# Placement of the per-head constant reload (rotation biases, gains, sinks, decays) in the retention/attention round schedule of the second block

A Trainium2 kernel in raw Bass, reviewed for correctness before it was run.

## The reference

~~~python
import jax, jax.numpy as jnp
from jax import lax
import numpy as np
D_MODEL = 1024
BATCH = 1
SEQ = 512
DEPTH = 1
GDN_HEADS = 8
GDN_DK = 128
GDN_DV = 128
GDN_CONV = 4
GDN_CHUNK = 64
FOX_HEADS = 8
FOX_DH = 128
FOX_BLOCK = 128
D_FF = 4 * D_MODEL
EPS = 1e-6
GDN_QK_W = GDN_HEADS * GDN_DK
GDN_V_W = GDN_HEADS * GDN_DV
FOX_W = FOX_HEADS * FOX_DH
IN_SPLITS = (GDN_QK_W, GDN_QK_W, GDN_V_W, GDN_V_W, GDN_HEADS, GDN_HEADS,
             FOX_W, FOX_W, FOX_W, FOX_HEADS, D_MODEL, D_MODEL)
N_IN = sum(IN_SPLITS)
def rmsnorm(x, g):
    xf = x.astype(jnp.float32)
    y = xf * lax.rsqrt(jnp.mean(xf * xf, axis=-1, keepdims=True) + EPS)
    return (y * g.astype(jnp.float32)).astype(x.dtype)
def l2norm(x):
    xf = x.astype(jnp.float32)
    return xf * lax.rsqrt(jnp.sum(xf * xf, axis=-1, keepdims=True) + EPS)
def to_heads(x, n_heads):
    b, t, w = x.shape
    return x.reshape(b, t, n_heads, w // n_heads).transpose(0, 2, 1, 3)
def causal_depthwise_conv(x, w):
    k_width = w.shape[0]
    t = x.shape[1]
    xp = jnp.pad(x, ((0, 0), (k_width - 1, 0), (0, 0)))
    y = xp[:, 0:t] * w[0]
    for i in range(1, k_width):
        y = y + xp[:, i:i + t] * w[i]
    return y
def gated_delta_rule_chunked(q, k, v, g, beta):
    b, h, t, dk = q.shape
    dv = v.shape[-1]
    c = GDN_CHUNK
    n = t // c
    q = q.reshape(b, h, n, c, dk)
    k = k.reshape(b, h, n, c, dk)
    v = v.reshape(b, h, n, c, dv)
    g = g.reshape(b, h, n, c)
    beta = beta.reshape(b, h, n, c)
    G = jnp.cumsum(g, axis=-1)
    diff = G[..., :, None] - G[..., None, :]
    tri_incl = jnp.tril(jnp.ones((c, c), dtype=bool))
    tri_strict = jnp.tril(jnp.ones((c, c), dtype=bool), -1)
    decay = jnp.where(tri_incl, jnp.exp(jnp.where(tri_incl, diff, 0.0)), 0.0)
    kk = jnp.einsum('bhncd,bhnsd->bhncs', k, k)
    a_mat = jnp.where(tri_strict, beta[..., None] * kk * decay, 0.0)
    eye = jnp.eye(c, dtype=jnp.float32)
    rhs = jnp.concatenate([v * beta[..., None], k * (beta * jnp.exp(G))[..., None]], axis=-1)
    a_full = jnp.broadcast_to(a_mat + eye, (b, h, n, c, c))
    sol = lax.linalg.triangular_solve(a_full, rhs, left_side=True, lower=True,
                                      unit_diagonal=True)
    value, k_cum = sol[..., :dv], sol[..., dv:]
    attn_intra = jnp.einsum('bhncd,bhnsd->bhncs', q, k) * decay
    q_dec = q * jnp.exp(G)[..., None]
    g_last = G[..., -1:]
    k_dec = k * jnp.exp(g_last - G)[..., None]
    chunk_decay = jnp.exp(g_last[..., 0])
    def step(s, inp):
        value_c, kcum_c, attn_c, qdec_c, kdec_c, dec_c = inp
        v_new = value_c - jnp.einsum('bhcd,bhde->bhce', kcum_c, s)
        o = (jnp.einsum('bhcd,bhde->bhce', qdec_c, s)
             + jnp.einsum('bhcs,bhse->bhce', attn_c, v_new))
        s = s * dec_c[..., None, None] + jnp.einsum('bhcd,bhce->bhde', kdec_c, v_new)
        return s, o
    xs = tuple(jnp.moveaxis(a, 2, 0) for a in (value, k_cum, attn_intra, q_dec, k_dec, chunk_decay))
    s0 = jnp.zeros((b, h, dk, dv), jnp.float32)
    _, o = lax.scan(step, s0, xs)
    return jnp.moveaxis(o, 0, 2).reshape(b, h, t, dv)
def forgetting_attention(q, k, v, log_f):
    t = q.shape[2]
    cum = jnp.cumsum(log_f, axis=-1)
    scale = FOX_DH ** -0.5
    outs = []
    for i in range(t // FOX_BLOCK):
        q0 = i * FOX_BLOCK
        q1 = q0 + FOX_BLOCK
        s = (jnp.einsum('bhqd,bhkd->bhqk', q[:, :, q0:q1], k[:, :, :q1]) * scale
             + cum[:, :, q0:q1, None] - cum[:, :, None, :q1])
        mask = (q0 + jnp.arange(FOX_BLOCK))[:, None] >= jnp.arange(q1)[None, :]
        p = jax.nn.softmax(jnp.where(mask, s, -jnp.inf), axis=-1)
        outs.append(jnp.einsum('bhqk,bhkd->bhqd', p, v[:, :, :q1]))
    return jnp.concatenate(outs, axis=2)
def first_inputs(seed: int = 0) -> dict:
    key = jax.random.key(seed)
    ks = jax.random.split(key, 20)
    f32 = jnp.float32
    def nrm(k, shape, fan_in):
        return jax.random.normal(k, shape, f32) * (fan_in ** -0.5)
    def gain(k, shape):
        return 1.0 + 0.02 * jax.random.normal(k, shape, f32)
    dt = jnp.exp(jax.random.uniform(ks[5], (DEPTH, GDN_HEADS), f32,
                                    minval=float(np.log(1e-3)), maxval=float(np.log(1e-1))))
    return {
        "x": jax.random.normal(ks[0], (BATCH, SEQ, D_MODEL), f32),
        "norm_mix_g": gain(ks[1], (DEPTH, D_MODEL)),
        "w_in": nrm(ks[2], (DEPTH, D_MODEL, N_IN), D_MODEL),
        "gdn_conv_w": nrm(ks[3], (DEPTH, GDN_CONV, 2 * GDN_QK_W + GDN_V_W), GDN_CONV),
        "gdn_a_log": jnp.log(jax.random.uniform(ks[4], (DEPTH, GDN_HEADS), f32, minval=1.0, maxval=16.0)),
        "gdn_dt_bias": dt + jnp.log(-jnp.expm1(-dt)),
        "gdn_norm_g": gain(ks[6], (DEPTH, GDN_DV)),
        "fox_q_norm_g": gain(ks[7], (DEPTH, FOX_DH)),
        "fox_k_norm_g": gain(ks[8], (DEPTH, FOX_DH)),
        "fox_f_bias": jax.random.uniform(ks[9], (DEPTH, FOX_HEADS), f32, minval=2.0, maxval=6.0),
        "w_proj_gdn": nrm(ks[10], (DEPTH, GDN_V_W, D_MODEL), GDN_V_W),
        "w_proj_fox": nrm(ks[11], (DEPTH, FOX_W, D_MODEL), FOX_W),
        "w_out": nrm(ks[12], (DEPTH, D_MODEL, D_MODEL), D_MODEL),
        "norm_mlp_g": gain(ks[13], (DEPTH, D_MODEL)),
        "w_up": nrm(ks[14], (DEPTH, D_MODEL, D_FF), D_MODEL),
        "w_down": nrm(ks[15], (DEPTH, D_FF, D_MODEL), D_FF),
    }
def first_block(x, norm_mix_g, w_in, gdn_conv_w, gdn_a_log, gdn_dt_bias, gdn_norm_g,
              fox_q_norm_g, fox_k_norm_g, fox_f_bias, w_proj_gdn, w_proj_fox, w_out,
              norm_mlp_g, w_up, w_down):
    f32 = jnp.float32
    b, t, _ = x.shape
    split_idx = [int(i) for i in np.cumsum(IN_SPLITS)[:-1]]
    for l in range(DEPTH):
        u = rmsnorm(x, norm_mix_g[l])
        proj = u @ w_in[l]
        (gq, gk, gv, gz, ga, gb, fq, fk, fv, ff, gate_a, gate_b) = jnp.split(proj, split_idx, axis=-1)
        qkv = jax.nn.silu(causal_depthwise_conv(jnp.concatenate([gq, gk, gv], axis=-1), gdn_conv_w[l]))
        cq, ck, cv = jnp.split(qkv, [GDN_QK_W, 2 * GDN_QK_W], axis=-1)
        qh = l2norm(to_heads(cq, GDN_HEADS)) * (GDN_DK ** -0.5)
        kh = l2norm(to_heads(ck, GDN_HEADS))
        vh = to_heads(cv, GDN_HEADS).astype(f32)
        beta = jax.nn.sigmoid(gb.astype(f32)).transpose(0, 2, 1)
        g = (-jnp.exp(gdn_a_log[l].astype(f32))
             * jax.nn.softplus(ga.astype(f32) + gdn_dt_bias[l].astype(f32))).transpose(0, 2, 1)
        o_a = gated_delta_rule_chunked(qh, kh, vh, g, beta).transpose(0, 2, 1, 3)
        z = gz.reshape(b, t, GDN_HEADS, GDN_DV).astype(f32)
        o_a = rmsnorm(o_a, gdn_norm_g[l]) * jax.nn.silu(z)
        y_a = o_a.reshape(b, t, GDN_V_W).astype(x.dtype) @ w_proj_gdn[l]
        fqh = rmsnorm(to_heads(fq, FOX_HEADS), fox_q_norm_g[l]).astype(f32)
        fkh = rmsnorm(to_heads(fk, FOX_HEADS), fox_k_norm_g[l]).astype(f32)
        fvh = to_heads(fv, FOX_HEADS).astype(f32)
        log_f = jax.nn.log_sigmoid(ff.astype(f32) + fox_f_bias[l].astype(f32)).transpose(0, 2, 1)
        o_b = forgetting_attention(fqh, fkh, fvh, log_f).transpose(0, 2, 1, 3)
        y_b = o_b.reshape(b, t, FOX_W).astype(x.dtype) @ w_proj_fox[l]
        merged = jax.nn.sigmoid(gate_a) * y_a + jax.nn.sigmoid(gate_b) * y_b
        h = x + merged @ w_out[l]
        hn = rmsnorm(h, norm_mlp_g[l])
        x = h + jnp.square(jax.nn.relu(hn @ w_up[l])) @ w_down[l]
    return x
RET_HEADS = 4
RET_QK_DIM = 128
RET_V_DIM = 256
RET_CHUNK = 128
ATTN_Q_HEADS = 16
ATTN_KV_HEADS = 2
ATTN_HEAD_DIM = 64
WINDOW = 128
ATTN_BLOCK = 128
D_FF_2 = -(-8 * D_MODEL // (3 * 256)) * 256
ROPE_THETA = 10000.0
RET_QK = RET_HEADS * RET_QK_DIM
RET_V = RET_HEADS * RET_V_DIM
ATTN_Q = ATTN_Q_HEADS * ATTN_HEAD_DIM
ATTN_KV = ATTN_KV_HEADS * ATTN_HEAD_DIM
SPLITS = [RET_QK, RET_QK, RET_V, RET_V, ATTN_Q, ATTN_KV, ATTN_KV, D_MODEL, D_MODEL]
D_IN = sum(SPLITS)
SPLIT_IDX = [int(v) for v in np.cumsum(SPLITS)[:-1]]
def rms_norm(x, g):
    xf = x.astype(jnp.float32)
    y = xf * lax.rsqrt(jnp.mean(xf * xf, axis=-1, keepdims=True) + EPS)
    return (y * g.astype(jnp.float32)).astype(x.dtype)
def rotary(x, pos):
    d = x.shape[-1]
    half = d // 2
    inv_freq = ROPE_THETA ** (-jnp.arange(half, dtype=jnp.float32) / half)
    ang = pos.astype(jnp.float32)[:, None] * inv_freq[None, :]
    cos = jnp.cos(ang)[None, :, None, :]
    sin = jnp.sin(ang)[None, :, None, :]
    xf = x.astype(jnp.float32)
    x1, x2 = xf[..., :half], xf[..., half:]
    out = jnp.concatenate([x1 * cos - x2 * sin, x2 * cos + x1 * sin], axis=-1)
    return out.astype(x.dtype)
def retention_chunkwise(q, k, v):
    B, S, H, dk = q.shape
    dv = v.shape[-1]
    C = RET_CHUNK
    N = S // C
    log_gamma = jnp.log1p(-jnp.exp2(-5.0 - jnp.arange(H, dtype=jnp.float32)))
    idx = jnp.arange(C, dtype=jnp.float32)
    rel = idx[:, None] - idx[None, :]
    intra_decay = jnp.where(rel[None] >= 0,
                            jnp.exp(log_gamma[:, None, None] * jnp.maximum(rel, 0.0)[None]), 0.0)
    q_decay = jnp.exp(log_gamma[:, None] * (idx + 1.0))[None, :, :, None]
    k_decay = jnp.exp(log_gamma[:, None] * (C - 1.0 - idx))[None, :, :, None]
    chunk_decay = jnp.exp(log_gamma * C)[None, :, None, None]
    qf = q.astype(jnp.float32) * (dk ** -0.5)
    kf = k.astype(jnp.float32)
    vf = v.astype(jnp.float32)
    to_chunks = lambda t: t.reshape(B, N, C, H, t.shape[-1]).transpose(1, 0, 3, 2, 4)
    qc, kc, vc = to_chunks(qf), to_chunks(kf), to_chunks(vf)
    def step(state, inp):
        qn, kn, vn = inp
        scores = jnp.einsum('bhcd,bhsd->bhcs', qn, kn) * intra_decay
        inner = jnp.einsum('bhcs,bhse->bhce', scores, vn)
        cross = jnp.einsum('bhcd,bhde->bhce', qn, state) * q_decay
        new_state = state * chunk_decay + jnp.einsum('bhsd,bhse->bhde', kn * k_decay, vn)
        return new_state, inner + cross
    state0 = jnp.zeros((B, H, dk, dv), jnp.float32)
    _, out = lax.scan(step, state0, (qc, kc, vc))
    return out.transpose(1, 0, 3, 2, 4).reshape(B, S, H, dv)
def head_group_norm(y, g):
    B, S, H, dv = y.shape
    mu = jnp.mean(y, axis=-1, keepdims=True)
    yc = y - mu
    var = jnp.mean(yc * yc, axis=-1, keepdims=True)
    yn = (yc * lax.rsqrt(var + EPS)).reshape(B, S, H * dv)
    return yn * g.astype(jnp.float32)
def sliding_window_sink_attention(q, k, v, sinks):
    B, S, Hq, d = q.shape
    Hkv = k.shape[2]
    G = Hq // Hkv
    C = ATTN_BLOCK
    N = S // C
    qb = q.reshape(B, N, C, Hkv, G, d)
    pad = ((0, 0), (C, 0), (0, 0), (0, 0))
    kp = jnp.pad(k, pad).reshape(B, N + 1, C, Hkv, d)
    vp = jnp.pad(v, pad).reshape(B, N + 1, C, Hkv, d)
    kb = jnp.concatenate([kp[:, :-1], kp[:, 1:]], axis=2)
    vb = jnp.concatenate([vp[:, :-1], vp[:, 1:]], axis=2)
    scores = jnp.einsum('bnqhgd,bnkhd->bnhgqk', qb, kb).astype(jnp.float32) * (d ** -0.5)
    qi = jnp.arange(C)[:, None]
    kj = jnp.arange(2 * C)[None, :]
    rel = C + qi - kj
    key_pos = jnp.arange(N)[:, None, None] * C + kj[None] - C
    mask = (rel[None] >= 0) & (rel[None] < WINDOW) & (key_pos >= 0)
    scores = jnp.where(mask[None, :, None, None], scores, -1e30)
    sink = sinks.astype(jnp.float32).reshape(1, 1, Hkv, G, 1, 1)
    m = jnp.maximum(jnp.max(scores, axis=-1, keepdims=True), sink)
    e = jnp.exp(scores - m)
    probs = e / (jnp.sum(e, axis=-1, keepdims=True) + jnp.exp(sink - m))
    out = jnp.einsum('bnhgqk,bnkhd->bnqhgd', probs.astype(v.dtype), vb)
    return out.reshape(B, S, Hq, d)
def second_inputs(seed: int = 0) -> dict:
    key = jax.random.key(seed)
    ks = jax.random.split(key, 16)
    nrm = lambda k, shape, fan_in: jax.random.normal(k, shape, jnp.float32) * (fan_in ** -0.5)
    gain = lambda k, shape: 1.0 + 0.02 * jax.random.normal(k, shape, jnp.float32)
    return {
        "x": jax.random.normal(ks[0], (BATCH, SEQ, D_MODEL), jnp.float32),
        "ln1_g": gain(ks[1], (DEPTH, D_MODEL)),
        "w_in": nrm(ks[2], (DEPTH, D_MODEL, D_IN), D_MODEL),
        "b_in": 0.02 * jax.random.normal(ks[3], (DEPTH, D_IN), jnp.float32),
        "ret_norm_g": gain(ks[4], (DEPTH, RET_V)),
        "w_ret_out": nrm(ks[5], (DEPTH, RET_V, D_MODEL), RET_V),
        "attn_sinks": 0.5 * jax.random.normal(ks[6], (DEPTH, ATTN_Q_HEADS), jnp.float32),
        "w_attn_out": nrm(ks[7], (DEPTH, ATTN_Q, D_MODEL), ATTN_Q),
        "w_out": nrm(ks[8], (DEPTH, D_MODEL, D_MODEL), D_MODEL),
        "ln2_g": gain(ks[9], (DEPTH, D_MODEL)),
        "w_ffn_gate": nrm(ks[10], (DEPTH, D_MODEL, D_FF_2), D_MODEL),
        "w_ffn_up": nrm(ks[11], (DEPTH, D_MODEL, D_FF_2), D_MODEL),
        "w_ffn_down": nrm(ks[12], (DEPTH, D_FF_2, D_MODEL), D_FF_2),
        "lnf_g": gain(ks[13], (D_MODEL,)),
    }
def second_block(x, ln1_g, w_in, b_in, ret_norm_g, w_ret_out, attn_sinks, w_attn_out, w_out,
              ln2_g, w_ffn_gate, w_ffn_up, w_ffn_down, lnf_g):
    B, S, _ = x.shape
    pos = jnp.arange(S, dtype=jnp.int32)
    for l in range(DEPTH):
        h = rms_norm(x, ln1_g[l])
        proj = h @ w_in[l] + b_in[l]
        rq, rk, rv, rg, aq, ak, av, gate_a, gate_b = jnp.split(proj, SPLIT_IDX, axis=-1)
        rq = rotary(rq.reshape(B, S, RET_HEADS, RET_QK_DIM), pos)
        rk = rotary(rk.reshape(B, S, RET_HEADS, RET_QK_DIM), pos)
        ry = retention_chunkwise(rq, rk, rv.reshape(B, S, RET_HEADS, RET_V_DIM))
        ry = head_group_norm(ry, ret_norm_g[l]).astype(x.dtype)
        branch_a = (jax.nn.silu(rg) * ry) @ w_ret_out[l]
        aq = rotary(aq.reshape(B, S, ATTN_Q_HEADS, ATTN_HEAD_DIM), pos)
        ak = rotary(ak.reshape(B, S, ATTN_KV_HEADS, ATTN_HEAD_DIM), pos)
        ay = sliding_window_sink_attention(aq, ak, av.reshape(B, S, ATTN_KV_HEADS, ATTN_HEAD_DIM),
                                           attn_sinks[l])
        branch_b = ay.reshape(B, S, ATTN_Q) @ w_attn_out[l]
        merged = jax.nn.sigmoid(gate_a) * branch_a + jax.nn.sigmoid(gate_b) * branch_b
        x = x + merged @ w_out[l]
        h2 = rms_norm(x, ln2_g[l])
        x = x + (jax.nn.silu(h2 @ w_ffn_gate[l]) * (h2 @ w_ffn_up[l])) @ w_ffn_down[l]
    return rms_norm(x, lnf_g)
def setup_inputs(seed=0):
    out = dict(first_inputs(seed))
    for name, value in second_inputs(seed + 1).items():
        if name != "x":
            out[name + "_2"] = value
    return out
def reference(
    x, norm_mix_g, w_in, gdn_conv_w, gdn_a_log, gdn_dt_bias, gdn_norm_g, fox_q_norm_g,
    fox_k_norm_g, fox_f_bias, w_proj_gdn, w_proj_fox, w_out, norm_mlp_g, w_up, w_down, ln1_g_2,
    w_in_2, b_in_2, ret_norm_g_2, w_ret_out_2, attn_sinks_2, w_attn_out_2, w_out_2, ln2_g_2,
    w_ffn_gate_2, w_ffn_up_2, w_ffn_down_2, lnf_g_2,
):
    x = first_block(
        x, norm_mix_g, w_in, gdn_conv_w, gdn_a_log, gdn_dt_bias, gdn_norm_g, fox_q_norm_g,
        fox_k_norm_g, fox_f_bias, w_proj_gdn, w_proj_fox, w_out, norm_mlp_g, w_up, w_down,
    )
    return second_block(
        x, ln1_g_2, w_in_2, b_in_2, ret_norm_g_2, w_ret_out_2, attn_sinks_2, w_attn_out_2,
        w_out_2, ln2_g_2, w_ffn_gate_2, w_ffn_up_2, w_ffn_down_2, lnf_g_2,
    )
_drawn_inputs = setup_inputs
def setup_inputs(seed=0):
    import zlib
    import numpy as np
    out = dict(_drawn_inputs(seed))
    spreads = {}
    factors = {'norm_mix_g': 3.9,
     'gdn_norm_g': 7.448,
     'fox_q_norm_g': 8.0,
     'fox_k_norm_g': 8.0,
     'norm_mlp_g': 2.804,
     'ln1_g_2': 5.96,
     'b_in_2': 3.689,
     'ret_norm_g_2': 24.643,
     'attn_sinks_2': 200.0,
     'ln2_g_2': 17.281,
     'lnf_g_2': 21.591}
    for name, (base, spread) in spreads.items():
        noise = np.random.default_rng([zlib.crc32(name.encode()), seed]).standard_normal(out[name].shape)
        drawn = base * np.exp(spread * noise) if base else spread * noise
        out[name] = __import__('jax').numpy.asarray(drawn.astype(out[name].dtype))
    for name, factor in factors.items():
        out[name] = (out[name] * factor).astype(out[name].dtype)
    return out
~~~

## The kernel before

This version passed the check below.

Parts that the change does not touch are left out, as marked.

~~~python
from contextlib import ExitStack
import numpy as np
import concourse.bass as bass
from concourse import mybir
from concourse.alu_op_type import AluOpType as ALU
ACT = mybir.ActivationFunctionType
AX = mybir.AxisListType
F32 = mybir.dt.float32
F32R = mybir.dt.float32r
P = 128
T = 512
NT = T // P
D = 1024
KT = D // P
EPS = 1e-6
HEADS = 8
LEVELS = 7
HB = 64
HW = NT * HB
SCALE = float(P) ** -0.5
SLOTS = 4
DVE_STEPS, LATE_STEPS = 26, 10
LEAD = 2
AHEAD = 2
AHEAD2 = 4
RET_HEADS = 4
# ... lines 27 to 96 left out
def program(nc, dram, out):
# ... lines 98 to 112 left out
    h_store = nc.dram_tensor("residual_store", (P, KT * T), F32, kind="Internal").ap()
# ... lines 114 to 116 left out
    with ExitStack() as ctx:
# ... lines 118 to 123 left out
        BASE, LIMIT = 16 * KiB + 256, 207 * KiB
        ctx.enter_context(nc.sbuf_tensor("arena", [P, (128 + LIMIT) // 4], F32))
# ... lines 126 to 165 left out
        ps = [ctx.enter_context(nc.psum_tensor(f"bank{n}", [P, T], F32)) for n in range(8)]
# ... lines 167 to 169 left out
        def sem(name):
            if name not in sems:
                sems[name] = ctx.enter_context(nc.semaphore(name))
# ... lines 173 to 218 left out
        Q_G, Q_LF, Q_LFPREV, Q_GCUM, Q_BETA, Q_EG, Q_EGL, Q_LFC = range(8)
        NQ = 8
# ... lines 221 to 231 left out
        S_Q, S_FQ, S_K, S_FK = range(4)
        ssc, rsc, root = head("ssc", [P, 3, NT]), head("rsc", [P, 3, NT]), head("root_powers", [P, 3, NT])
        R_K, R_FQ, R_FK = range(3)
        cols = head("cols", [P, 4, NT])
        C_W, C_NW, C_RFQ, C_VB = range(4)
# ... lines 237 to 269 left out
        ORDER = """gr cr fvt s0.0 dif s0.1 colb fr bd s0.2 eg fk s0.3 kk th3 s0.4 S0 s0.5 z0 s0.6 xt sl3 E0 s0.7 dm qk s1.0 Y1
                   e0 s1.1 tv P0 s1.2 vp s1.3 s1.4 X1 kpd T0 S1 s1.5 E1 s1.6 Y2 qd P1 s1.7 O0 s2.0 X2 e1 T1 S2 s2.1
                   E2 cv0.0 s2.2 Y3 O1 s2.3 cv0.1 P2 X3 s2.4 cv0.2 s2.5 Y4 T2 s2.6 S3 cv0.3 s2.7 X4 E3 s3.0 e2 O2 s3.1 Y5
                   th0 P3 s3.2 cv1.0 s3.3 X5 T3 cv1.1 s3.4 sl0 s3.5 Y6 O3 cv1.2 s3.6 tq s3.7 X6 cv1.3 s4.0 e3 s4.1 vk
                   th1 s4.2 s4.3 r0 sl1 s4.4 r1 tfq s4.5 v1 cv2.0 s4.6 s4.7 r2 tk s5.0 v2 e4 s5.1 cv2.1 s5.2 r3 tfk
                   s5.3 v3 cv2.2 s5.4 osq cv2.3 s5.5 s5.6 s5.7 on th2 s6.0 e5 s6.1 ot sl2 s6.2 oa s6.3 cola s6.4 colh
                   s6.5 s6.6 s6.7 e6""".split()
        LATE = {"cv0.0", "cv0.1", "cv0.2", "cv0.3", "cv1.0", "cv1.1", "cv1.2", "cv1.3", "cv2.0", "cv2.1", "cv2.2",
                "cv2.3", "th0", "th1", "th2", "sl0", "sl1", "sl2", "tq", "tfq", "tk", "tfk", "cola", "colh"}
# ... lines 279 to 293 left out
        FIRST = [t for t in ORDER if is_slab(t) or is_evac(t) or t in LATE]
# ... lines 295 to 316 left out
        HEAD_BANK = [0, 1, 0, 1, 0, 1, 0]
# ... lines 318 to 537 left out
        MLP_PARTS = 4
# ... lines 539 to 548 left out
                for j in range(16):
                    if j < 2 and not first:
                        pe.wait_ge(sem("h_part"), 8 * i + j - 1)
                    elif 2 <= j < 10:
                        pe.wait_ge(sem("relu"), 8 * i + j - 1)
                    elif j >= 10:
                        pe.wait_ge(sem("h_new"), KT + j - 9) if is_last(i) else \
                            pe.wait_ge(sem("h_part"), 8 * i + j - 9)
                    if j < 8:
                        if first and j == 0:
                            pe.wait_ge(sem("h_new"), KT)
                        for k in range(KT):
                            products_and_norm(pe, ph_mlp, i, j, k, bank_slab[j % 2][:], 1)
                        continue
                    for k in range(KT):
                        if j == 8:
                            pe.wait_ge(sem("hid_lo"), 8 * i + k + 1)
                        slab_products(pe, ph_mlp, i, j, bank_slab[j % 2][:], y_hi, y_lo, ks=(k,))
            mlp_parts(pe, part)
        def mlp_act(act):
            def part(i):
                for j in range(16):
                    split_hi(act, ph_mlp, i, j + LEAD)
                    if 1 <= j <= 8:
                        hidden(i, j - 1)
                    if isinstance(i, int) and i == MLP_PARTS - 1 and j >= 9:
                        part_hi(act, 2, j - 9)
                        norm_act_square(act, 2, j - 9)
            def hidden(i, t):
                act.wait_ge(sem("relu"), 8 * i + t + 1)
                act.activation(tmp[2 + t % 2][:], tmp[t % 2][:], ACT.Square).then_inc(sem("hid_sq"), 1)
                act.wait_ge(sem("hid_sq"), 8 * i + t + 1)
                act.copy(y_hi[:, t, :], tmp[2 + t % 2][:]).then_inc(sem("hid_hi"), 1)
            mlp_parts(act, part)
            part_hi(act, 2, KT - 1)
            norm_act_square(act, 2, KT - 1)
        def mlp_pool(pool):
            def part(i):
                for j in range(16):
                    split_lo(pool, ph_mlp, i, j + LEAD)
                    if is_last(i) and j >= 9:
                        norm_pool_add(pool, 2, j - 9)
            mlp_parts(pool, part)
            norm_pool_add(pool, 2, KT - 1)
            norm_pool_scale(pool, 2)
        def mlp_dve(dve):
            def part(i):
                for j in range(16):
                    if 1 <= j <= 8:
                        t = j - 1
                        dve.wait_ge(sem("hid_hi"), 8 * i + t + 1)
                        dve.tensor_tensor(y_lo[:, t, :], tmp[2 + t % 2][:], y_hi[:, t, :].bitcast(F32), ALU.subtract)\
                            .then_inc(sem("hid_lo"), 1)
                    dve.wait_ge(s_used, ph_mlp.index(i, j) + 1)
                    if j < 8:
                        if j >= 2:
                            dve.wait_ge(sem("hid_sq"), 8 * i + j - 1)
                        dve.scalar_tensor_tensor(out=tmp[j % 2][:], in0=bank_slab[j % 2][:], scalar=0.0, in1=r_row[:],
                                                 op0=ALU.max, op1=ALU.mult).then_inc(sem("relu"), 1)
                    else:
                        residual_add(dve, bank_slab[j % 2], j - 8, count=is_last(i))
                    if is_last(i) and j >= 9:
                        part_lo(dve, 2, j - 9)
            mlp_parts(dve, part)
            part_lo(dve, 2, KT - 1)
            norm_dve(dve, 2)
            norm_dve_row(dve, 2)
        tab = Bump(152 * KiB, 176 * KiB)
        cos_r, sin_r, cos_a, sin_a = [tab(n, [P, T]) for n in ("cos_ret", "sin_ret", "cos_att", "sin_att")]
        decay_t = tab("ret_decay_t", [P, RET_HEADS, P])
        q_decay = tab("ret_q_decay", [P, RET_HEADS, P])
        band = tab("band_mask", [P, 2, P])
        small2 = Bump(small.at, LIMIT)
        k_decay = small2("ret_k_decay", [P, RET_HEADS, 2])
        bias_cols = small2("bias_cols", [P, 2, 2 + 8 * RET_HEADS])
        bias_gate = small2("bias_gate", [P, 2 * KT])
        ret_gain = small2("ret_gain", [P, RET_HEADS, 2])
        sink_cols = small2("sink_cols", [P, RET_HEADS, 4])
        hb = small2("round_bias", [P, 8])
        hq = small2("turn_bias", [P, 2, 8])
        hg, hd, hs = [small2(n, [P, w]) for n, w in (("round_gain", 2), ("round_decay", 2), ("round_sinks", 4))]
        gn_stats, gn_mv = small2("gn_stats", [P, NT, 6]), small2("gn_mean_var", [P, NT, 2])
        gsc, grs = small2("gn_ms", [P, NT]), small2("gn_rs", [P, NT])
        nm2, ls2, es2 = [small2(n, [P, 2, NT]) for n in ("att_neg_max", "att_sum", "att_sink")]
        rd2 = small2("att_inv", [P, NT, 2])
        TAB2 = [("cos_r", cos_r), ("sin_r", sin_r), ("cos_a", cos_a), ("sin_a", sin_a), ("decay_t", decay_t),
                ("q_decay", q_decay), ("band", band), ("k_decay", k_decay), ("bias_cols", bias_cols),
                ("bias_gate", bias_gate), ("ret_gain", ret_gain), ("sink_cols", sink_cols)]
        N_TAB2 = len(TAB2)
        w2 = Bump(112 * KiB, 152 * KiB)
        r_q, r_k = w2("ret_q_raw", [P, T]), w2("ret_k_raw", [P, T])
        r_v = [w2(f"ret_v_raw{n}", [P, T]) for n in range(2)]
        r_g = [w2(f"ret_g_raw{n}", [P, T]) for n in range(2)]
        a_q = [w2(f"att_q{n}", [P, T]) for n in range(2)]
        yt_at = w2.at
        q_r, k_r = w2("ret_q", [P, T]), w2("ret_k", [P, T])
        y_tok = at("ret_y_tok", [P, NT, 2 * P], yt_at)
        kdec2, v_tok = w2("ret_k_dec", [P, T]), w2("ret_v_tok", [P, NT, 2 * P])
        sc_t, q_dec2 = w2("ret_scores_t", [P, T]), w2("ret_q_dec", [P, T])
        pt2 = w2("att_probs_t", [P, NT, 2 * P])
        lg = [w2("att_logits0", [P, NT, 2 * P]), tab("att_logits1", [P, NT, 2 * P])]
        st2 = [tab(f"ret_state{n}", [P, 2 * P]) for n in range(3)]
        sw, k_cur = tab("att_q_swapped", [P, T]), tab("att_k", [P, T])
        kv_dup = at("att_kv_dup", [P, 2, T], 192 * KiB)
        av_tok = small2("att_v_tok", [P, NT, P])
        gn_th = [sc_t, q_dec2]
        R_DEST = [r_q, r_k, r_v[0], r_v[1], a_q[0], a_q[1], r_g[0], r_g[1]]
        ORDER2 = """rb L0 s0.0 tv s0.1 lg0 s0.2 s0.3 E0 tk s0.4 lg1 s0.5 sc s0.6 E1 s0.7 s1.0 e0 qd s1.1 s1.2 T0 M0 s1.3 swa1
                    s1.4 O0 s1.5 T1 M1 s1.6 ra1 s1.7 O1 s2.0 e1 s2.1 on0 s2.2 s2.3 L1 s2.4 ot0 s2.5 lg2 s2.6 ev0 s2.7 E2
                    s3.0 e2 lg3 sp0 s3.1 s3.2 sp1 s3.3 E3 s3.4 sp2 s3.5 T2 M2 s3.6 s3.7 ro tg s4.0 e3 O2 s4.1 T3 M3 bn
                    s4.2 sg s4.3 s4.4 O3 s4.5 nm s4.6 on1 s4.7 s5.0 ty s5.1 ot1 s5.2 ev1 yo s5.3 e4 s5.4 swan s5.5 s5.6
                    s5.7 s6.0 e5 ran swqn s6.1 s6.2 rbn s6.3 s6.4 rqn swkn s6.5 s6.6 s6.7 s7.0 e6 s7.1 rkn s7.2 s7.3
                    s7.4 s7.5 s7.6 s7.7 e7""".split()
        NEXT2 = ["swan", "ran", "rbn", "swqn", "rqn", "swkn", "rkn"]
        LAST2 = [tok for tok in ORDER2 if tok not in NEXT2]
        FIRST2 = []
        for j in range(ph_kv.n):
            FIRST2 += [f"s{j}.0"] + ([f"e{j - 1}"] if j else []) + [f"s{j}.{t}" for t in range(1, KT)]
        FIRST2.insert(FIRST2.index("s2.4"), "kva")
        FIRST2.insert(FIRST2.index("s3.4"), "kvr")
        FIRST2.insert(FIRST2.index("s4.6"), "kvb")
        FIRST2.append(f"e{ph_kv.n - 1}")
        for tok, place in zip(("rbn", "swqn", "swkn", "rqn", "rkn", "swan", "ran"),
                              ("s5.6", "s6.2", "s6.4", "s6.6", "s7.2", "s8.2", "s8.6")):
            FIRST2.insert(FIRST2.index(place), tok)
        def ret_rounds(eng, per_round):
            per_round(FIRST2, ph_kv, 0, None)
            with eng.Fori(0, RET_HEADS - 1) as i:
                per_round(ORDER2, ph_ret, i, i)
            per_round(LAST2, ph_gates2, 0, RET_HEADS - 1)
        L_BANKS = [(bC, bD), (bE, bF)]
        def ret_pe(pe, tiles, transposes):
            def per_round(tokens, ph, i, c):
                def slab(j, t):
                    if t == 0:
                        q = ph.index(i, j) - ph_kv.first
                        if not (isinstance(q, int) and q < 2):
                            pe.wait_ge(sem("taken2"), q - 1)
                        else:
                            pe.wait_ge(sem("h_new"), 2 * KT)
                    products_and_norm(pe, ph, i, j, t, bank_slab[j % 2][:], 2 if ph is ph_kv else None)
                def kva():
                    pe.wait_ge(sem("taken2"), 2)
                    transposes(bD, k_r).then_inc(sem("kv_ps"), 1)
                def tv():
                    pe.wait_ge(sem("taken2"), 8 * c + 6)
                    pe.wait_ge(sem("att_out"), 2 * c + 1)
                    transposes(bA, r_v[0]).then_inc(sem("tv2_ps"), 1)
                    transposes(bB, r_v[1]).then_inc(sem("tv2_ps"), 1)
                def tk():
                    pe.wait_ge(sem("rot"), 2 * c + 2)
                    pe.wait_ge(sem("v_tok"), 2 * c + 1)
                    transposes(bA, k_r).then_inc(sem("tk2_ps"), 1)
                def sc():
                    pe.wait_ge(sem("v_tok"), 2 * c + 2)
                    tiles(bB, k_r, q_r).then_inc(sem("sc_ps"), 1)
                def sp(n):
                    if n == 0:
                        pe.wait_ge(sem("kdec2"), c + 1)
                        pe.wait_ge(sem("lg"), 4 * c + 3)
                    if n == 2:
                        pe.wait_ge(sem("state2"), 3 * c + 1)
                    pe.matmul((bC, bD, bC)[n][:, 0:2 * P], kdec2[:, n * P:(n + 1) * P], v_tok[:, n, :],
                              start=True, stop=True).then_inc(sem("sp_ps"), 1)
                def ro():
                    pe.wait_ge(sem("sc_t"), c + 1)
                    pe.wait_ge(sem("q_dec2"), c + 1)
                    pe.wait_ge(sem("state2"), 3 * c + 3)
                    for n in range(NT):
                        q = slice(n * P, (n + 1) * P)
                        out_ = (bC, bD)[n // 2][:, (n % 2) * 2 * P:(n % 2 + 1) * 2 * P]
                        mm = pe.matmul(out_, sc_t[:, q], v_tok[:, n, :], start=True, stop=n == 0)
                        if n > 0:
                            mm = pe.matmul(out_, q_dec2[:, q], st2[n - 1][:], start=False, stop=True)
                        if n % 2:
                            mm.then_inc(sem("ro_ps"), 1)
                def ty():
                    pe.wait_ge(sem("y_norm"), c + 1)
                    for e, bank in enumerate((bC, bD)):
                        for n in range(NT):
                            mm = pe.transpose(bank[:, n * P:(n + 1) * P], y_tok[:, n, e * P:(e + 1) * P], ident[:])
                        mm.then_inc(sem("ty_ps"), 1)
                def logits(a_):
                    if a_ == 0:
                        pe.wait_ge(sem("kv_cur"), c + 2)
                    else:
                        pe.wait_ge(sem("lg"), 4 * c + 2)
                        pe.wait_ge(sem("pt2"), 2 * (4 * c + 2))
                    pe.wait_ge(sem("rot_a"), 2 * c + a_ + 1)
                    pe.sem_inc(sem("logits_begun"), 1)
                    for b in range(NT):
                        at_, k0 = 2 * P * (b % 2), max(b - 1, 0) * P
                        for u in range(2):
                            half = slice(64 * u, 64 * u + 64)
                            mm = pe.matmul(L_BANKS[u][b // 2][:, at_ + (P if b == 0 else 0):at_ + 2 * P],
                                           a_q[a_][half, b * P:(b + 1) * P], k_cur[half, k0:(b + 1) * P],
                                           start=True, stop=True)
                            if b == NT - 1:
                                mm.then_inc(sem("lg_ps"), 1)
                def probs_t(u):
                    pe.wait_ge(sem("exp2"), 4 * c + u + 1)
                    if u % 2 == 0:
                        pe.wait_ge(sem("lg"), 4 * c + u + 2)
                    else:
                        pe.wait_ge(sem("pt2"), 2 * (4 * c + u))
                    for b in range(NT):
                        for w in range(1 if b == 0 else 0, 2):
                            mm = pe.transpose((bE, bF)[b // 2][:, (2 * (b % 2) + w) * P:(2 * (b % 2) + w + 1) * P],
                                              lg[u % 2][:, b, w * P:(w + 1) * P], ident[:])
                        if b % 2:
                            mm.then_inc(sem("pt2_ps"), 1)
                def outs(u):
                    if u == 0:
                        pe.wait_ge(sem("kdec2"), c + 1)
                    if u == 2:
                        pe.wait_ge(sem("att_scaled"), 2 * c + 1)
                    pe.wait_ge(sem("pt2"), 2 * (4 * c + u + 1))
                    v_heads = av_tok[:].rearrange("p n (v d) -> p v n d", v=2)
                    for b in range(NT):
                        cols_ = slice((2 * b + u % 2) * 64, (2 * b + u % 2 + 1) * 64)
                        for w in range(1 if b == 0 else 0, 2):
                            val = v_heads[:, bass.ds(c // 2, 1), b - 1 + w, :].rearrange("p a d -> p (a d)")
# ... lines 771 to 773 left out
                def ot(a_):
# ... lines 775 to 779 left out
                    transposes(bB, a_out).then_inc(sem("att_t_ps"), 1)
                stages = {"kva": kva, "tv": tv, "tk": tk, "sc": sc, "ro": ro, "ty": ty}
                for n in range(3):
                    stages[f"sp{n}"] = lambda n=n: sp(n)
# ... lines 784 to 791 left out
        def ret_act(act):
# ... lines 793 to 797 left out
            def per_round(tokens, ph, i, c):
# ... lines 799 to 813 left out
                def swa1():
                    act.wait_ge(sem("rot_a"), 2 * c + 1)
                    swap(sw, a_q[1], 32).then_inc(sem("swap_a"), 1)
                def swan():
                    act.wait_ge(sem("taken2"), 8 * to + 7)
                    swap(sw, a_q[0], 32).then_inc(sem("swap_a"), 1)
                    act.copy(k_cur[:], kv_dup[:, bass.ds(to // 2, 1), :].rearrange("p a t -> p (a t)"))\
                        .then_inc(sem("kv_cur"), 1)
                def swrn(n):
                    act.wait_ge(sem("taken2"), 8 * to + 3 + n)
                    swap((sc_t, q_dec2)[n], (r_q, r_k)[n], 64).then_inc(sem("swap_r"), 1)
                def tv():
                    for e, bank in enumerate((bA, bB)):
                        act.wait_ge(sem("tv2_ps"), 2 * c + e + 1)
                        act.copy(v_tok[:, :, e * P:(e + 1) * P], c4(bank[:])).then_inc(sem("v_tok"), 1)
                def tk():
                    act.wait_ge(sem("tk2_ps"), c + 1)
                    act.activation(kdec2[:], bA[:], ACT.Copy, scale=hd[:, 0:1]).then_inc(sem("kdec2"), 1)
                def tg():
                    act.wait_ge(sem("ro_ps"), 2 * c + 2)
                    for e in range(2):
                        act.activation(gn_th[e][:], r_g[e][:], ACT.Tanh, scale=0.5).then_inc(sem("gn_tanh"), 1)
                def softmax(u):
                    act.wait_ge(sem("lg_max"), 4 * c + u + 1)
                    act.activation(es2[:, u % 2, :], nm2[:, u % 2, :], ACT.Exp, bias=hs[:, u:u + 1])
                    for b in range(NT):
                        x_ = lg[u % 2][:, b, P if b == 0 else 0:2 * P]
                        ins = act.activation(x_, x_, ACT.Exp, bias=nm2[:, u % 2, b:b + 1],
                                             accum_out=ls2[:, u % 2, b:b + 1])
                    ins.then_inc(sem("exp2"), 1)
                def probs_t(u):
                    if u > 0:
                        act.wait_ge(sem("o2_ps"), 4 * c + u)
                    for h, bank in enumerate((bE, bF)):
                        act.wait_ge(sem("pt2_ps"), 2 * (4 * c + u) + h + 1)
                        lo = P if h == 0 else 0
                        act.copy(pt2[:, 2 * h:2 * h + 2, :].rearrange("p b c -> p (b c)")[:, lo:], bank[:, lo:])\
                            .then_inc(sem("pt2"), 1)
                def ev(a_):
                    act.wait_ge(sem("att_t_ps"), 2 * c + a_ + 1)
                    act.copy(br_b[:, bass.ds(2 * c + a_, 1), :].rearrange("p a t -> p (a t)"), bB[:])\
                        .then_inc(sem("att_out"), 1)
                stages = {"kva": kva, "kvb": kvb, "tv": tv, "tk": tk, "tg": tg, "swqn": lambda: swrn(0),
                          "swkn": lambda: swrn(1), "swa1": swa1, "swan": swan}
                for a_ in range(2):
                    stages[f"ev{a_}"] = lambda a_=a_: ev(a_)
                for u in range(4):
                    stages[f"E{u}"] = lambda u=u: softmax(u)
                    stages[f"T{u}"] = lambda u=u: probs_t(u)
                run(tokens, stages, slab, None)
            ret_rounds(act, per_round)
        RET_STEPS, RET_NEXT = 17, 7
        def ret_dve(dve, step):
            start = [0]
            def dyn(ap):
                return ap.rearrange("p a c -> p (a c)")
            def rotate(swapped, src, dst, cos, sin, done, b=None):
                if b is None:
                    step(dve.tensor_tensor(swapped[:], swapped[:], sin[:], ALU.mult))
                    step(dve.tensor_tensor(dst[:], src[:], cos[:], ALU.mult))
                else:
                    step(dve.scalar_tensor_tensor(out=swapped[:], in0=swapped[:], scalar=hq[:, 1, b:b + 1], in1=sin[:],
                                                  op0=ALU.add, op1=ALU.mult))
                    step(dve.scalar_tensor_tensor(out=dst[:], in0=src[:], scalar=hq[:, 0, b:b + 1], in1=cos[:],
                                                  op0=ALU.add, op1=ALU.mult))
                dve.tensor_tensor(dst[:], dst[:], swapped[:], ALU.add).then_inc(sem(done), 1)
            def per_round(tokens, ph, i, c):
                to = 0 if c is None else c + 1
                if c is not None:
                    step.rounds(start[0], RET_STEPS, c)
                def evac(j):
                    if ph is ph_kv:
                        dst = (q_r, k_r)[j][:] if j < 2 else R_DEST[j - 2][:]
                        bias = bias_cols[:, 0, j:j + 1]
                        if j == 0:
                            dve.wait_ge(sem("ld_tab2"), 16 * N_TAB2)
                    else:
                        dst, bias = R_DEST[j][:] if ph is ph_ret else h_res[:, j, :], hb[:, j:j + 1]
                        if ph is ph_gates2 and j == 0:
                            dve.wait_ge(sem("stored_h"), 16)
                        if j in (2, 3):
                            dve.wait_ge(sem("tv2_ps"), 2 * c + j - 1)
                    dve.wait_ge(s_used, ph.index(i, j) + 1)
                    if ph is ph_kv:
                        m, biased = j - 2, 2
                    else:
                        m, biased = j, 6 + 4 * i if ph is ph_ret else 6 + 4 * (RET_HEADS - 1)
                    if ph is not ph_gates2 and m in (0, 1, 4, 5):
                        dve.tensor_tensor(dst, bank_slab[j % 2][:], r_row[:], ALU.mult).then_inc(sem("taken2"), 1)
                        return
                    if ph is ph_gates2:
                        biased = biased + m + 1
                    elif m < 0:
                        biased = m + 3
                    else:
                        biased = biased + (2, 3, 6, 7).index(m) + 1
                    dve.tensor_tensor(dst, bank_slab[j % 2][:], r_row[:], ALU.mult).then_inc(sem("scaled2"), 1)
                    dve.wait_ge(sem("scaled2"), biased)
                    dve.tensor_scalar(dst, dst, bias, None, ALU.add).then_inc(sem("taken2"), 1)
                def kvr():
                    dve.wait_ge(sem("kv_swap"), 1)
                    rotate(sc_t, q_r, q_r, cos_a, sin_a, "kv_rot")
                def rb():
                    dve.wait_ge(sem("taken2"), 8 * c + 10)
                    if ph is ph_ret:
                        step(dve.tensor_scalar(hb[:], bias_cols[:, 0, bass.ds(8 * i + 10, 8)], 1.0, None, ALU.mult))
                    else:
                        step(dve.tensor_copy(hb[:].rearrange("p (m g) -> p m g", g=2),
                                             bias_gate[:].rearrange("p (g m) -> p m g", g=2)[:, 0:AHEAD2, :]))
                def rbn():
                    if c is not None:
                        dve.wait_ge(sem("exp2"), 4 * c + 4)
                    dve.tensor_scalar(hq[:], bias_cols[:, :, bass.ds(8 * to + 2, 8)], 1.0, None, ALU.mult)
                    dve.tensor_scalar(hg[:], dyn(ret_gain[:, bass.ds(to, 1), :]), 0.5, None, ALU.mult)
                    dve.tensor_scalar(hs[:], dyn(sink_cols[:, bass.ds(to, 1), :]), 1.0, None, ALU.mult)
                    step(dve.tensor_scalar(hd[:], dyn(k_decay[:, bass.ds(to, 1), :]), 1.0, None, ALU.mult))
                def rotn(n):
                    dve.wait_ge(sem("swap_r"), 2 * to + n + 1)
                    rotate((sc_t, q_dec2)[n], (r_q, r_k)[n], (q_r, k_r)[n], cos_r, sin_r, "rot", n)
                def rota(n):
                    dve.wait_ge(sem("swap_a"), 2 * (c if n else to) + n + 1)
                    rotate(sw, a_q[n], a_q[n], cos_a, sin_a, "rot_a", 4 + n)
                def sc():
                    dve.wait_ge(sem("sc_ps"), c + 1)
                    dt = decay_t[:, bass.ds(c, 1), :].to_broadcast([P, NT, P])
                    dve.tensor_tensor(c4(sc_t[:]), c4(bB[:]), dt, ALU.mult).then_inc(sem("sc_t"), 1)
                def qd():
                    dve.wait_ge(sem("rot"), 2 * c + 2)
                    qd_ = q_decay[:, bass.ds(c, 1), :].to_broadcast([P, NT, P])
                    dve.tensor_tensor(c4(q_dec2[:]), c4(q_r[:]), qd_, ALU.mult).then_inc(sem("q_dec2"), 1)
                def sp(n):
                    dve.wait_ge(sem("sp_ps"), 3 * c + n + 1)
                    bank = (bC, bD, bC)[n]
                    if n == 0:
                        dve.tensor_copy(st2[0][:], bank[:, 0:2 * P]).then_inc(sem("state2"), 1)
                    else:
                        dve.wait_ge(sem("state2"), 3 * c + n)
                        dve.scalar_tensor_tensor(out=st2[n][:], in0=st2[n - 1][:], scalar=hd[:, 1:2],
                                                 in1=bank[:, 0:2 * P], op0=ALU.mult, op1=ALU.add)\
                            .then_inc(sem("state2"), 1)
                def y_chunk(n):
                    return (bC, bD)[n // 2][:, (n % 2) * 2 * P:(n % 2 + 1) * 2 * P]
                def bn():
                    for n in range(NT):
                        dve.wait_ge(sem("ro_ps"), 2 * c + n // 2 + 1)
                        ins = dve.bn_stats(gn_stats[:, n, :], y_chunk(n))
                    step(ins)
                    dve.sem_inc(sem("gn_stats_done"), 1)
                    for n in range(NT):
                        ins = dve.bn_aggr(gn_mv[:, n, :], gn_stats[:, n, :])
                    step(ins)
                    dve.tensor_scalar(gsc[:], gn_mv[:, :, 1], 1.0, EPS, ALU.mult, ALU.add).then_inc(sem("gn_ms"), 1)
                def nm():
                    dve.wait_ge(sem("gn_scale"), c + 1)
                    for n in range(NT):
                        ins = dve.tensor_scalar(y_tok[:, n, :], y_chunk(n), gn_mv[:, n, 0:1], grs[:, n:n + 1],
                                                ALU.subtract, ALU.mult)
                    ins.then_inc(sem("y_norm"), 1)
                def sg():
                    for e in range(2):
                        dve.wait_ge(sem("gn_tanh"), 2 * c + e + 1)
                        ins = dve.scalar_tensor_tensor(out=r_g[e][:], in0=gn_th[e][:], scalar=1.0, in1=r_g[e][:],
                                                       op0=ALU.add, op1=ALU.mult)
                    step(ins)
                def yo():
                    for e, bank in enumerate((bC, bD)):
                        dve.wait_ge(sem("ty_ps"), 2 * c + e + 1)
                        dst = br_a[:, bass.ds(2 * c + e, 1), :].rearrange("p a t -> p (a t)")
                        dve.scalar_tensor_tensor(out=dst, in0=bank[:], scalar=hg[:, e:e + 1], in1=r_g[e][:],
                                                 op0=ALU.mult, op1=ALU.mult).then_inc(sem("ret_out"), 1)
                def logits(u):
                    dve.wait_ge(sem("lg_ps"), 4 * c + u + 1)
                    if u >= 2:
                        dve.wait_ge(sem("pt2_ps"), 2 * (4 * c + u - 1))
                    x_, y_ = L_BANKS[u % 2]
                    dst, bd = lg[u % 2], band[:].rearrange("p w c -> p (w c)")
                    dve.scalar_tensor_tensor(out=dst[:, 0, P:2 * P], in0=x_[:, P:2 * P], scalar=0.125,
                                             in1=band[:, 1, :], op0=ALU.mult, op1=ALU.add)
                    dve.scalar_tensor_tensor(out=dst[:, 1, :], in0=x_[:, 2 * P:4 * P], scalar=0.125, in1=bd,
                                             op0=ALU.mult, op1=ALU.add)
                    dve.scalar_tensor_tensor(out=dst[:, 2:4, :], in0=y_[:].rearrange("p (b c) -> p b c", b=2),
                                             scalar=0.125, in1=bd.unsqueeze(1).to_broadcast([P, 2, 2 * P]),
                                             op0=ALU.mult, op1=ALU.add).then_inc(sem("lg"), 1)
                    dve.wait_ge(sem("lg"), 4 * c + u + 1)
                    step(dve.tensor_reduce(nm2[:, u % 2, :], dst[:], AX.X, ALU.max))
                    dve.tensor_scalar(nm2[:, u % 2, :], nm2[:, u % 2, :], hs[:, u:u + 1], -1.0, ALU.max, ALU.mult)\
                        .then_inc(sem("lg_max"), 1)
                def sums(u):
                    dve.wait_ge(sem("exp2"), 4 * c + u + 1)
                    dve.tensor_tensor(rd2[:, :, u % 2], ls2[:, u % 2, :], es2[:, u % 2, :], ALU.add)\
                        .then_inc(sem("att_sum"), 1)
                    dve.wait_ge(sem("att_sum"), 4 * c + u + 1)
                    dve.reciprocal(rd2[:, :, u % 2], rd2[:, :, u % 2]).then_inc(sem("att_inv"), 1)
                def on2(a_):
                    dve.wait_ge(sem("o2_ps"), 4 * c + 2 * a_ + 2)
                    dve.wait_ge(sem("att_inv"), 4 * c + 2 * a_ + 2)
                    if a_ == 1:
                        dve.wait_ge(sem("att_t_ps"), 2 * c + 1)
                    dve.tensor_tensor(a_out[:].rearrange("p (m d) -> p m d", d=64),
                                      bA[:].rearrange("p (m d) -> p m d", d=64),
                                      rd2[:].rearrange("p n u -> p (n u)").unsqueeze(2).to_broadcast([P, 2 * NT, 64]),
                                      ALU.mult).then_inc(sem("att_scaled"), 1)
                stages = {"kvr": kvr, "rb": rb, "rbn": rbn, "rqn": lambda: rotn(0), "rkn": lambda: rotn(1),
                          "ran": lambda: rota(0), "ra1": lambda: rota(1), "sc": sc, "qd": qd, "bn": bn,
                          "nm": nm, "sg": sg, "yo": yo}
                for n in range(3):
                    stages[f"sp{n}"] = lambda n=n: sp(n)
                for a_ in range(2):
                    stages[f"on{a_}"] = lambda a_=a_: on2(a_)
                for u in range(4):
                    stages[f"lg{u}"] = lambda u=u: logits(u)
                    stages[f"M{u}"] = lambda u=u: sums(u)
                if c is None:
                    dve.wait_ge(sem("norm_row"), 3)
                    for n in range(2):
                        ins = dve.memset(lg[n][:, 0, 0:P], -1e30)
                    step(ins)
                run(tokens, stages, None, evac)
                if c is None:
                    start[0] = step.value()
                else:
                    assert step.n == RET_STEPS - (RET_NEXT if ph is ph_gates2 else 0), step.n
            ret_rounds(dve, per_round)
            step.straight(start[0] + RET_HEADS * RET_STEPS - RET_NEXT)
            dve.wait_ge(sem("ret_out"), 2 * RET_HEADS)
            dve.wait_ge(sem("att_out"), 2 * RET_HEADS + 1)
            dve.tensor_scalar(ms_col[:], ms_col[:], 1.0, None, ALU.mult).then_inc(sem("branches_done"), 1)
# ... lines 1041 to 1050 left out
        FFN_PARTS = [(ph_ffn, 0, 8), (ph_ffn, 1, 8), (ph_ffn_end, 0, FF2_TILES - 16)]
# ... lines 1052 to 1224 left out
        def _(pe):
# ... lines 1226 to 1235 left out
            LO, HI = slice(0, HB), slice(HB, P)
# ... lines 1237 to 1881 left out
def kernel(**inputs):
# ... lines 1883 to 1886 left out
    dram = {name: nc.dram_tensor(name, a.shape, mybir.dt.from_np(a.dtype), kind="ExternalInput").ap()
            for name, a in arrays.items()}
    out = nc.dram_tensor("out_t", (D, T), F32, kind="ExternalOutput").ap()
# ... lines 1890 to 1893 left out
~~~

## The change

Each round of the second block's head loop prepares the next head: it evacuates raw projections, swaps halves on ScalarE, and rotates on VectorE with the bias folded into the rotation through `hq`. The change moves the stage `rbn`, which reloads `hq`, `hg`, `hs` and `hd` for the next head, from after the attention rotation `ran` to just after `swan`. All three rotations of the next head then read that head's biases. Because the reload now sits close behind `yo`, which reads the old `hg`, a wait on `ret_out` is added before the overwrite.

~~~diff
--- before.py
+++ after.py
@@ -655,10 +655,10 @@
         R_DEST = [r_q, r_k, r_v[0], r_v[1], a_q[0], a_q[1], r_g[0], r_g[1]]
         ORDER2 = """rb L0 s0.0 tv s0.1 lg0 s0.2 s0.3 E0 tk s0.4 lg1 s0.5 sc s0.6 E1 s0.7 s1.0 e0 qd s1.1 s1.2 T0 M0 s1.3 swa1
                     s1.4 O0 s1.5 T1 M1 s1.6 ra1 s1.7 O1 s2.0 e1 s2.1 on0 s2.2 s2.3 L1 s2.4 ot0 s2.5 lg2 s2.6 ev0 s2.7 E2
                     s3.0 e2 lg3 sp0 s3.1 s3.2 sp1 s3.3 E3 s3.4 sp2 s3.5 T2 M2 s3.6 s3.7 ro tg s4.0 e3 O2 s4.1 T3 M3 bn
-                    s4.2 sg s4.3 s4.4 O3 s4.5 nm s4.6 on1 s4.7 s5.0 ty s5.1 ot1 s5.2 ev1 yo s5.3 e4 s5.4 swan s5.5 s5.6
-                    s5.7 s6.0 e5 ran swqn s6.1 s6.2 rbn s6.3 s6.4 rqn swkn s6.5 s6.6 s6.7 s7.0 e6 s7.1 rkn s7.2 s7.3
+                    s4.2 sg s4.3 s4.4 O3 s4.5 nm s4.6 on1 s4.7 s5.0 ty s5.1 ot1 s5.2 ev1 yo s5.3 e4 s5.4 swan rbn s5.5 s5.6
+                    s5.7 s6.0 e5 ran swqn s6.1 s6.2 s6.3 s6.4 rqn swkn s6.5 s6.6 s6.7 s7.0 e6 s7.1 rkn s7.2 s7.3
                     s7.4 s7.5 s7.6 s7.7 e7""".split()
         NEXT2 = ["swan", "ran", "rbn", "swqn", "rqn", "swkn", "rkn"]
         LAST2 = [tok for tok in ORDER2 if tok not in NEXT2]
         FIRST2 = []
@@ -922,8 +922,9 @@
                                              bias_gate[:].rearrange("p (g m) -> p m g", g=2)[:, 0:AHEAD2, :]))
                 def rbn():
                     if c is not None:
                         dve.wait_ge(sem("exp2"), 4 * c + 4)
+                        dve.wait_ge(sem("ret_out"), 2 * c + 2)
                     dve.tensor_scalar(hq[:], bias_cols[:, :, bass.ds(8 * to + 2, 8)], 1.0, None, ALU.mult)
                     dve.tensor_scalar(hg[:], dyn(ret_gain[:, bass.ds(to, 1), :]), 0.5, None, ALU.mult)
                     dve.tensor_scalar(hs[:], dyn(sink_cols[:, bass.ds(to, 1), :]), 1.0, None, ALU.mult)
                     step(dve.tensor_scalar(hd[:], dyn(k_decay[:, bass.ds(to, 1), :]), 1.0, None, ALU.mult))
~~~

## The check

The check is the build for the chip, then a run in the instruction-level simulator with its race detector on. The run must end, and the outputs must be finite and agree with the reference within bounds. The ways it can end:

A. it passes
B. a data race: two accesses to the same memory (SBUF, PSUM or DRAM) that nothing orders, a PSUM bank conflict among them
C. a semaphore race: a wait that different increments can meet, or an increment or clear that is not ordered with a wait and can change what the wait sees
D. deadlock or hang: instructions wait on each other for ever, whether the build finds the cycle, the simulator stops, or the run times out
E. NaN or inf turns up in an output or on the way
F. wrong values: finite, but they differ from the reference by more than the check allows
G. a read of memory that was never written or still holds another tile's data, or an access out of bounds
H. the build refuses the kernel: no space, an operand or instruction that the hardware rules do not allow, or a check of the builder such as low-precision accumulation
I. the chip stops the program with an error

## The review, before the run

The VectorE order at the end of a looped round becomes `... nm on1 yo e4 rbn e5 ran rqn e6 rkn e7`. Before it was `yo e4 e5 ran rbn rqn ...`. No other visible stage table contains `rbn`. `LAST2` filters it out, and `FIRST2` is built separately and already puts `rbn` first, so only the `Fori` rounds c = 0..2 change.

**`hq`.** Only VectorE touches it. `ra1` reads column 5 of head c at s1.6, long before `rbn`, and both of its reads end in `step`. After `rbn`, `ran` reads column 4, `rqn` column 0 and `rkn` column 1, all for head c+1. In the old order `ran` read column 4 while it still held head c. The new order matches `bias_cols[:, :, bass.ds(8 * to + 2, 8)]`. The old error was a small bias difference beside projections scaled by a gain near 6, so passing with it is plausible. The new values move toward the reference.

**`hg`.** The only reader is `yo`, on the same engine, with just `e4` in between. The old distance included `ran`'s steps; the new one does not. `dve.wait_ge(sem("ret_out"), 2 * c + 2)` closes this. `yo` increments twice per round, so after round c the count is exactly 2(c+1). The final wait `2 * RET_HEADS` agrees with that count. VectorE is the only visible incrementer, and the next increment comes in the following round, so no other increment can meet the wait.

**`hs`.** ScalarE reads it in `softmax(u)`, and VectorE reads it in the `nm2` operation. `exp2 >= 4 * c + 4` covers all four softmaxes; the increment is on the last Exp, after the `es2` read in ScalarE order. Each softmax waited on `lg_max`, so the VectorE reads are covered too. `M3` already waited for the same value earlier, so the wait cannot stall here.

**`hd`.** ScalarE `tk` reads column 0, and the chain `kdec2`, `sp0`, `sp_ps` reaches VectorE well before. VectorE `sp1` and `sp2` read column 1, and PE `ro` waits `state2` at 3c+3 before the `ro_ps` that `bn` needs. All old reads are ordered before the reload.

**Next readers.** The last write in `rbn` carries `step`, so `ran` starts after the in-order group of four has completed. ScalarE's next `tk` follows `rot`, through PE and `tk2_ps`. The next softmax follows `lg_max`. Both are signalled by later VectorE work.

**Deadlock.** Both waits in `rbn` are on events that precede it: `yo` on VectorE itself, and E3, already required by `M3`. `e5` is delayed only by four small operations. `swan` needs `taken2 >= 8 * to + 7`. After `e4` the count is 10 + 8c + 5 = 8c + 15, which is the same number, and `rbn` does not come between `e4` and that increment.

**Step counts.** The seven next-head steps remain: one in `rbn` and two each in `ran`, `rqn` and `rkn`. The assertion against `RET_STEPS` and `RET_NEXT` holds, and offsets follow emission order.

**Bounds and build.** With `to` at most 3, the `bias_cols` slice ends at column 34 of 34. The expression 2c+2 is already used for waits on this engine, for example on `rot`. No buffer, bank, shape or dtype changes, and `hb` is untouched by `rbn`.

**Least trusted place:** the `hg` overwrite soon after `yo`. The added wait names exactly the last read's completion, so the suspicion is closed. What remains is omitted code that might touch `ret_out` or check the order list, and the output tolerance.

Chances: A 94%, B 2%, C 1%, D 1%, E 0.2%, F 1.2%, G 0.2%, H 0.3%, I 0.1%.

Forecast: A.

## The result

The version passed the check. It also gave the right result on a Trainium2 chip.

## An earlier try

An earlier version of this change failed with a data race:

~~~text
RaceCondition: Single-core race (core 0)
WRITE(round_gain_174) without proper synchronization with prior op READ(round_gain_174) which is DVE instruction #1078, but this WRITE is only synchronized with DVE instructions through #1076.
Prior Instruction I-10428 : DVE TensorScalarPtr out=[dt.float32@branch_a_63_set:R[DVE_tmp_10426][[4096, 128], [1, 512]]] in=[dt.float32@bank4_set:[[512, 128], [1, 512]], dt.float32@round_gain_174_set:[[2, 128], [1, 1]], dt.float32@ret_g_raw0_189_set:[[512, 128], [1, 512]]] op0=AluOpType.mult reverse0=False op1=AluOpType.mult reverse1=False apply_transpose=False is_tensor_scalar_addr=False is_scalar_tensor_tensor=True is_tensor_tensor_scan=False negate_second_output=False  update:S[ret_out]++1
Current Instruction I-10451 : DVE TensorScalarPtr out=[dt.float32@round_gain_174_set:[[2, 128], [1, 2]]] in=[dt.float32@ret_gain_170_set:R[DVE_tmp_10456][[8, 128], [1, 2]], 0.5] op0=AluOpType.mult reverse0=False op1=AluOpType.bypass reverse1=False apply_transpose=False is_tensor_scalar_addr=False is_scalar_tensor_tensor=False is_tensor_tensor_scan=False negate_second_output=False 
~~~

From that version to this one:

~~~diff
--- before.py
+++ after.py
@@ -917,18 +917,19 @@
                     dve.wait_ge(sem("taken2"), 8 * c + 10)
                     if ph is ph_ret:
                         step(dve.tensor_scalar(hb[:], bias_cols[:, 0, bass.ds(8 * i + 10, 8)], 1.0, None, ALU.mult))
                     else:
                         step(dve.tensor_copy(hb[:].rearrange("p (m g) -> p m g", g=2),
                                              bias_gate[:].rearrange("p (g m) -> p m g", g=2)[:, 0:AHEAD2, :]))
                 def rbn():
                     if c is not None:
                         dve.wait_ge(sem("exp2"), 4 * c + 4)
+                        dve.wait_ge(sem("ret_out"), 2 * c + 2)
                     dve.tensor_scalar(hq[:], bias_cols[:, :, bass.ds(8 * to + 2, 8)], 1.0, None, ALU.mult)
                     dve.tensor_scalar(hg[:], dyn(ret_gain[:, bass.ds(to, 1), :]), 0.5, None, ALU.mult)
                     dve.tensor_scalar(hs[:], dyn(sink_cols[:, bass.ds(to, 1), :]), 1.0, None, ALU.mult)
                     step(dve.tensor_scalar(hd[:], dyn(k_decay[:, bass.ds(to, 1), :]), 1.0, None, ALU.mult))
                 def rotn(n):
                     dve.wait_ge(sem("swap_r"), 2 * to + n + 1)
                     rotate((sc_t, q_dec2)[n], (r_q, r_k)[n], (q_r, k_r)[n], cos_r, sin_r, "rot", n)
                 def rota(n):
                     dve.wait_ge(sem("swap_a"), 2 * (c if n else to) + n + 1)
~~~

## Which parts matter

Each of these was run through the same check:

- the change without its part at lines 659 to 660 (from `s4.2 sg s4.3 s4.4 O3 s4.5 nm s4.6 on1 s4.7 s5.0 ty s5.1 ot1 s5.2 ev1 y`) of the kernel before: passed the check
- the change without its part at lines 926 to 926 (from `dve.tensor_scalar(hq[:], bias_cols[:, :, bass.ds(8 * to + 2, 8)], 1.0,`) of the kernel before: failed with a data race ("RaceCondition: Single-core race (core 0) / WRITE(round_gain_174) without proper synchronization with prior op READ(round_gain_174) which is DVE instruction #1078, but this WRITE is only synchronized with DVE instructions through #1076. / Prior Instruction I-10428 : DVE TensorScalarPtr out=[dt.float32@branch_a_63_set:R[DVE_tmp_10426][[4096, 128], [1, 512]]] in=[dt.float32@bank4_set:[[512, 128], [1, 512]], dt.float32@round_gain_174_set:[[2, 128], [1, 1]], dt.float32@ret_g_raw0_189_set:[[512, 128], [1, 512]]] op0=AluOpType.mult reverse0=False op1=AluOpType.")

## Why

The change moves `rbn` so that VectorE runs `yo e4 rbn e5 ran` in the looped rounds, where it ran `yo e4 e5 ran rbn` before. Three questions decide the outcome: whether the old constants are still being read, whether the new ones arrive in time, and whether any wait can fail to be met.

**`hg` (named `round_gain`).** `yo` reads `hg[:, e:e + 1]` in two instructions, and `rbn` then overwrites both columns.

In the old order `ran` stood between them. It begins with a wait on `swap_a` at `2 * to + 1`, which `swan` on ScalarE raises after its own wait for `taken2` at 8c + 15, the increment of `e4`, behind `yo` in VectorE's queue. That chain orders `yo` before the old `rbn`. The two multiplies of `ran` also go through `step`, whose body is left out. With `ran` moved behind `rbn`, only `e4` remains between. For j = 4 it is one multiply that increments `taken2`, with no wait on VectorE's own work.

The earlier try shows the consequence. The write of `round_gain` was "only synchronized with DVE instructions through #1076", while the read was #1078. That read takes `ret_g_raw0`, so it is the e = 0 instruction of `yo`.

The cure is `dve.wait_ge(sem("ret_out"), 2 * c + 2)`. `yo` adds two per round, so rounds 0, 1 and 2 wait for 2, 4 and 6, each time the second increment of the same round's `yo`. Leaving the wait out brings the same race back; putting it in passes.

A wait for `2 * c + 1` would have covered only the e = 0 read (not run). A wait for `2 * to + 2`, which is 2c + 4, would have asked for the next round's `yo`, which comes after `rbn` in the same queue, and would have hung (not run).

**`hs` and `hd`.** These were already covered, and the detector raised nothing on them in the passing runs. `exp2` at 4c + 4 follows all four softmaxes. Each softmax had waited for `lg_max`, which follows VectorE's own read of `hs`. For `hd`, `tk` is followed by `kdec2` and `sp0`, and the reads in `sp1` and `sp2` precede `state2` at 3c + 3, which `ro` awaits before `bn` can start.

**`hq`.** `ra1` reads column 5 of the current head long before the reload. After the reload `ran`, `rqn` and `rkn` read columns 4, 0 and 1 of head `to`. In the old order `ran` ran first, so for heads 1 to 3 it added the biases of heads 0 to 2. `FIRST2` already put `rbn` before `ran`, so head 0 was right.

**Waits and step counts.** The event that `ret_out` stands for precedes `rbn` in VectorE's queue, and `exp2` at 4c + 4 is already required by `M3`. `swan` needs `taken2` at 8c + 15, reached by `e4`, which still precedes `rbn`. The seven next-head steps are only reordered, so the assertion on `step.n` is unaffected.

**What the runs do not settle.** The old order passed, both in the version before and with the new wait added. The check therefore does not tell the stale bias in `ran` from the right one. That the new order adds the bias of the right head follows from the indices; no error figures are printed. Nor does the message name the wait that gave the detector its limit of #1076; counting back from #1078 over `on1`, the last instruction of `nm` fits, which `ty` awaits through `y_norm` before `yo` waits for `ty_ps`.

## On a chip

This version also gave the right result on a Trainium2 chip. Whether the version without the `ret_out` wait would go wrong on silicon is not shown: the Trainium skill's page "VectorE: DVE Perf Modes" reports stale same-engine reads after a write with no semaphore between, whereas this hazard is a write after a read.

## The review in hindsight

The forecast of A was right. The deciding step was the comparison "The old distance included `ran`'s steps; the new one does not", which found the ordering lost by the move. It named `ran`'s steps and not `ran`'s wait on `swap_a`, which by the code also ordered `yo` before the old `rbn`. It was followed by counting `ret_out` to "exactly 2(c+1)" after round c. The `hg` overwrite was named the least trusted place, and it is where the earlier try and the run without the wait both failed.

The review also saw that the old order gave `ran` the previous head's bias and that passing with it was plausible; the run without the reordering agrees. The claim that `ran` starts after all four writes of `rbn` rests on `step`, whose body is left out. No flaw shows in the rest.

## What to carry to other kernels

When a stage is moved earlier in one engine's queue, list what stood between it and the last reader of each buffer it overwrites, and ask which of those instructions carried a wait on the engine's own work, directly or through another engine. Here program order alone did not satisfy the race detector for a write after a read on VectorE; a wait on the reader's own increment, counted to its last read in that trip, did. A passing check does not show that every constant belongs to the right trip: a stale bias passed here, so check the index each reader sees as well as the order.
